# A change to a kernel

A Trainium2 kernel in Tile. Each change is traced through the code before it is run; then its result is given, and at the end why.

## The inputs

From the reference program:

~~~python
D_MODEL = 1024
BATCH = 1
SEQ = 1024
DEPTH = 1
PLE_DIM = 256
HEAD_DIM = 64
ATTN_WIDTH = D_MODEL // 2
ATTN_HEADS = ATTN_WIDTH // HEAD_DIM
SSM_WIDTH = D_MODEL - ATTN_WIDTH
SSM_GROUP = 16
SSM_GROUPS = SSM_WIDTH // SSM_GROUP
SSM_STATE = 64
MIX_WIDTH = ATTN_WIDTH + SSM_WIDTH
IN_WIDTH = 4 * ATTN_WIDTH + 2 * SSM_WIDTH
DILATED_CONFIGS = ((128, 1), (512, 4), (2048, 16))
BLOCK_Q = 128
EPS = 1e-6
DT_MIN = 1e-3
DT_MAX = 1e-1
kernel_name = "hymba_s5_longnet_hybrid"
_drawn_inputs = setup_inputs
def setup_inputs(seed: int = 0) -> dict:
    key = jax.random.key(seed)
    ks = jax.random.split(key, 24)
    f32 = jnp.float32
    nrm = lambda k, shape, scale: jax.random.normal(k, shape, f32) * scale
    x = nrm(ks[0], (BATCH, SEQ, D_MODEL), 1.0)
    p = nrm(ks[1], (DEPTH, BATCH, SEQ, PLE_DIM), 1.0)
    mix_norm = 1.0 + nrm(ks[2], (DEPTH, D_MODEL), 0.02)
    w_in = nrm(ks[3], (DEPTH, D_MODEL, IN_WIDTH), D_MODEL ** -0.5)
    q_norm = 1.0 + nrm(ks[4], (DEPTH, HEAD_DIM), 0.02)
    k_norm = 1.0 + nrm(ks[5], (DEPTH, HEAD_DIM), 0.02)
    n_idx = jnp.arange(SSM_STATE, dtype=f32)
    lambda_re = -0.5 + nrm(ks[6], (DEPTH, SSM_GROUPS, SSM_STATE), 0.01)
    lambda_im = math.pi * n_idx + nrm(ks[7], (DEPTH, SSM_GROUPS, SSM_STATE), 0.01)
    log_dt = jax.random.uniform(ks[8], (DEPTH, SSM_GROUPS), f32, math.log(DT_MIN), math.log(DT_MAX))
    b_re = nrm(ks[9], (DEPTH, SSM_GROUPS, SSM_STATE, SSM_GROUP), (2.0 * SSM_GROUP) ** -0.5)
    b_im = nrm(ks[10], (DEPTH, SSM_GROUPS, SSM_STATE, SSM_GROUP), (2.0 * SSM_GROUP) ** -0.5)
    c_re = nrm(ks[11], (DEPTH, SSM_GROUPS, SSM_GROUP, SSM_STATE), (2.0 * SSM_STATE) ** -0.5)
    c_im = nrm(ks[12], (DEPTH, SSM_GROUPS, SSM_GROUP, SSM_STATE), (2.0 * SSM_STATE) ** -0.5)
    d_skip = nrm(ks[13], (DEPTH, SSM_WIDTH), 1.0)
    w_glu = nrm(ks[14], (DEPTH, SSM_WIDTH, SSM_WIDTH), SSM_WIDTH ** -0.5)
    b_glu = nrm(ks[15], (DEPTH, SSM_WIDTH), 0.02)
    w_out = nrm(ks[16], (DEPTH, MIX_WIDTH, D_MODEL), MIX_WIDTH ** -0.5)
    ple_norm = 1.0 + nrm(ks[17], (DEPTH, D_MODEL), 0.02)
    w_ple_gate = nrm(ks[18], (DEPTH, D_MODEL, D_MODEL), D_MODEL ** -0.5)
    w_ple_proj = nrm(ks[19], (DEPTH, PLE_DIM, D_MODEL), PLE_DIM ** -0.5)
    return {"x": x, "p": p, "mix_norm": mix_norm, "w_in": w_in, "q_norm": q_norm,
            "k_norm": k_norm, "lambda_re": lambda_re, "lambda_im": lambda_im, "log_dt": log_dt,
            "b_re": b_re, "b_im": b_im, "c_re": c_re, "c_im": c_im, "d_skip": d_skip,
            "w_glu": w_glu, "b_glu": b_glu, "w_out": w_out, "ple_norm": ple_norm,
            "w_ple_gate": w_ple_gate, "w_ple_proj": w_ple_proj}
def setup_inputs(seed=0):
    import zlib
    import numpy as np
    out = dict(_drawn_inputs(seed))
    spreads = {}
    factors = {'mix_norm': 8.0,
     'q_norm': 8.0,
     'k_norm': 8.0,
     'lambda_re': 64.0,
     'lambda_im': 60.088,
     'log_dt': 60.4,
     'b_re': 64.0,
     'b_im': 64.0,
     'c_re': 64.0,
     'c_im': 64.0,
     'b_glu': 39.639,
     'ple_norm': 64.0,
     'p': 2.9,
     'w_ple_gate': 4.34,
     'w_ple_proj': 2.901}
    for name, (base, spread) in spreads.items():
        noise = np.random.default_rng([zlib.crc32(name.encode()), seed]).standard_normal(out[name].shape)
        drawn = base * np.exp(spread * noise) if base else spread * noise
        out[name] = __import__('jax').numpy.asarray(drawn.astype(out[name].dtype))
    for name, factor in factors.items():
        out[name] = (out[name] * factor).astype(out[name].dtype)
    return out
~~~

## The kernel

This version passes the check below. Parts that the changes do not touch are left out, as marked.

~~~python
import math
from contextlib import ExitStack
import numpy as np
import concourse.bass as bass
import concourse.tile as tile
from concourse import mybir
from concourse._compat import with_exitstack
F32 = mybir.dt.float32
F32R = mybir.dt.float32r
F16 = mybir.dt.float16
I32 = mybir.dt.int32
AF = mybir.ActivationFunctionType
OP = mybir.AluOpType
AX = mybir.AxisListType
BANKS = {"big": 2, "s": 3, "t": 2, "pv": 1}
PSUM = bass.MemoryType.PSUM
DRAM = bass.MemoryType.DRAM
AHEAD = 3000
RAWB = 2
P = 128
S = 1024
D = 1024
KT = 8
NB = 8
H = 8
G = 32
EPS = 1e-6
MAGIC = 12582912.0
PIO2 = (1.5703125, 4.837512969970703125e-4, 7.54978995489188216e-8)
LN2 = (0.693359375, -2.12194440e-4)
EXPC = (1.9875691500e-4, 1.3981999507e-3, 8.3334519073e-3, 4.1665795894e-2, 1.6666665459e-1, 5.0000001201e-1)
SINC = (-1.9515295891e-4, 8.3321608736e-3, -1.6666654611e-1)
COSC = (2.443315711809948e-5, -1.388731625493765e-3, 4.166664568298827e-2)
@with_exitstack
def hybrid_layer(ctx: ExitStack, tc: tile.TileContext, a: dict, dbg=None):
    nc = tc.nc
    V, A, Q, T = nc.vector, nc.scalar, nc.gpsimd, nc.tensor
    cp = ctx.enter_context(tc.tile_pool(name="cp", bufs=1))
    ps = ctx.enter_context(tc.tile_pool(name="ps", bufs=2, space=PSUM))
    dr = ctx.enter_context(tc.tile_pool(name="dr", bufs=1, space=DRAM))
    def bank(tag, name, shape=(P, 512)):
        return ps.tile(list(shape), F32, tag=tag, name=name, bufs=BANKS[tag])
    def const(name, shape, src):
        t = cp.tile(list(shape), F32, name=name)
        nc.sync.dma_start(t, src)
        return t
    def bcast_rows(ap, n):
        return ap.unsqueeze(0).to_broadcast([P, n])
    u_s = dr.tile([512, 8, P], F32, name="u_s")
    k_s = dr.tile([512, 240], F32, name="k_s")
    sg_s = dr.tile([512, S], F32, name="sg_s")
    sa_s = dr.tile([512, S], F32, name="sa_s")
    yg_s = dr.tile([512, S], F32, name="yg_s")
    h_s = dr.tile([D, S], F32, name="h_s")
    def mm3(o, lh, ll, rh, rl, first, last):
        T.matmul(o, lh, rh, start=first, stop=False)
        T.matmul(o, lh, rl, start=False, stop=False)
        T.matmul(o, ll, rh, start=False, stop=last)
    def rsqrt(pool, v, shape, tag):
        y = pool.tile(list(shape), I32, tag=tag + "y", name=tag + "y")
        t = pool.tile(list(shape), F32, tag=tag + "t", name=tag + "t")
        V.tensor_scalar(y, v.bitcast(I32), 1, None, op0=OP.logical_shift_right)
        V.tensor_scalar(y, y, -1.0, float(0x5F3759DF), op0=OP.mult, op1=OP.add)
        f = y.bitcast(F32)
        for _ in range(3):
            V.tensor_tensor(t, f, f, op=OP.mult)
            V.scalar_tensor_tensor(t, t, -0.5, v, op0=OP.mult, op1=OP.mult)
            V.scalar_tensor_tensor(f, t, 1.5, f, op0=OP.add, op1=OP.mult)
        return f
    mixn = const("mixn", [P, KT], a["mix_norm"])
    ident = cp.tile([P, P], F32, name="ident")
    wp = ctx.enter_context(tc.tile_pool(name="wp", bufs=4, side="right"))
    rp = ctx.enter_context(tc.tile_pool(name="rp", bufs=2, side="right"))
    ph1 = ExitStack()
    xp = ph1.enter_context(tc.tile_pool(name="xp", bufs=1, side="right"))
    kvp = ExitStack()
    vpool = kvp.enter_context(tc.tile_pool(name="vpool", bufs=1))
    sp = ExitStack()
    s1 = sp.enter_context(tc.tile_pool(name="s1", bufs=1))
    def load_w(pool, src, k, c0, tagp="w", gain=None, nbuf=8, norm=None):
        with tc.high_priority(offset=AHEAD):
            return load_w_(pool, src, k, c0, tagp, gain, nbuf, norm)
    def load_w_(pool, src, k, c0, tagp, gain, nbuf, norm):
        raw = wp.tile([P, 512], F32, tag="wr", name=f"{tagp}r{k}_{c0}", bufs=RAWB)
        nc.sync.dma_start(raw, src[k * P:(k + 1) * P, c0:c0 + 512])
        hi = pool.tile([P, 512], F32R, tag=tagp + "h", name=f"{tagp}h{k}_{c0}", bufs=nbuf)
        lo = pool.tile([P, 512], F32R, tag=tagp + "l", name=f"{tagp}l{k}_{c0}", bufs=nbuf)
        if norm is not None:
            A.activation(ev(f"fro{k}"), raw, AF.Square, scale=mixn[:, k:k + 1], accum_out=norm)
        if gain is None:
            A.activation(hi, raw, AF.Copy)
            (V if k % 2 else Q).tensor_tensor(lo, raw, hi.bitcast(F32), op=OP.subtract)
        else:
            A.activation(hi, raw, AF.Copy, scale=gain)
            V.scalar_tensor_tensor(lo, raw, gain, hi.bitcast(F32), op0=OP.mult, op1=OP.subtract)
        return hi, lo
    xh = [xp.tile([P, S], F32R, name=f"xh{k}") for k in range(KT)]
    xl = [xp.tile([P, S], F32R, name=f"xl{k}") for k in range(KT)]
    xrp = ExitStack()
    xq = xrp.enter_context(tc.tile_pool(name="xq", bufs=1, side="right"))
    ss = [xq.tile([P, S], F32, name=f"ss{j}") for j in range(2)]
    col = cp.tile([P, 3 * NB], F32, name="col")
    rcol, rsq_, vcol = col[:, 0:NB], col[:, NB:2 * NB], col[:, 2 * NB:3 * NB]
    rrow = xp.tile([P, S], F32, name="rrow")
    ones = cp.tile([P, P], F32, name="ones")
    V.memset(ones, 1.0)
    def stats(parts, name, out_col, out_row):
        t = bank("t", name + "c", (P, NB))
        for b in range(NB):
            for j, s_ in enumerate(parts):
                T.matmul(t[:, b:b + 1], s_[:, b * P:(b + 1) * P], ones[:, 0:1],
                         start=j == 0, stop=j == len(parts) - 1)
        V.tensor_scalar(vcol, t, 1.0 / D, EPS, op0=OP.mult, op1=OP.add)
        r = rsqrt(cp, vcol, [P, NB], "rs")
        V.tensor_copy(out_col, r)
        for n in range(2):
            m = bank("t", f"{name}r{n}")
            for b in range(4):
                T.matmul(m[:, b * P:(b + 1) * P], out_col[:, 4 * n + b:4 * n + b + 1].to_broadcast([P, P]),
                         ident, start=True, stop=True)
            V.tensor_copy(out_row[:, n * 512:(n + 1) * 512], m)
    wu = []
    acc = [bank(("big", "big", "s", "s", "s", "pv")[j], f"u{j}") for j in range(6)]
    for k in range(KT):
        xr = xq.tile([P, S], F32, tag="xr", name=f"xr{k}", bufs=4)
# ... lines 126 to 146 left out
        V.tensor_tensor(rsq_, rcol, rcol, op=OP.mult)
    xrp.close()
    def p16(name):
        return s1.tile([P, G, 16], F32, tag="p16", name=name, bufs=7)
    def par(name, shape, src):
        t = p16(name) if len(shape) == 3 else s1.tile(list(shape), F32, name=name)
        for hf in range(2):
            nc.sync.dma_start(t[hf * 64:(hf + 1) * 64], src)
        return t
    lre = par("lre", [P, G], a["lambda_re"])
    lim = par("lim", [P, G], a["lambda_im"])
    ldt = s1.tile([P, G], F32, name="ldt")
# ... lines 159 to 163 left out
    dsk = s1.tile([P, 4], F32, name="dsk")
    nc.sync.dma_start(dsk, a["d_skip"])
    eye16 = s1.tile([P, 16], F32, name="eye16")
    nc.sync.dma_start(eye16, a["eye16"])
    sgn = s1.tile([P, 1], F32, name="sgn")
# ... lines 169 to 171 left out
    def tmp(shape=(P, G), dt=F32, tag=None, bufs=12):
        cnt[0] += 1
        return s1.tile(list(shape), dt, tag=tag or "tmp", name=f"tmp{cnt[0]}", bufs=bufs)
    def named(n, shape=(P, G)):
        return s1.tile(list(shape), F32, name=n)
    def tt(o, x, y, op):
        V.tensor_tensor(o, x, y, op=op)
        return o
    def ts(o, x, s, op, s2_=None, op2=None):
        if op2 is None:
            V.tensor_scalar(o, x, s, None, op0=op)
        else:
            V.tensor_scalar(o, x, s, s2_, op0=op, op1=op2)
        return o
    def stt(o, x, s, y, op, op2):
        V.scalar_tensor_tensor(o, x, s, y, op0=op, op1=op2)
        return o
# ... lines 189 to 230 left out
    ev = ts(tmp(), od, -1.0, OP.mult, 1.0, OP.add)
# ... lines 232 to 262 left out
    def bc(x, n):
        return x.unsqueeze(2).to_broadcast([P, G, n])
    ba, bb = p16("ba"), p16("bb")
    w16 = p16("w16")
    Q.tensor_tensor(ba, bre, bc(scr, 16), op=OP.mult)
    tt(w16, bim, bc(sci, 16), OP.mult)
    tt(ba, ba, w16, OP.subtract)
    Q.tensor_tensor(bb, bim, bc(scr, 16), op=OP.mult)
# ... lines 271 to 280 left out
    ts(pb[64:128, :, 1], are[64:128], -1.0, OP.mult)
    def csq(ore, oim, xre, xim, norm=False):
        t = tt(tmp(), xim, xim, OP.mult)
        t2 = tt(tmp(), xre, xre, OP.mult)
        t3 = tt(tmp(), xre, xim, OP.mult)
# ... lines 286 to 340 left out
    def feat_tile(w, f, n, tag, name):
        o = bank(tag, name)
        c = slice(n * 512, (n + 1) * 512)
        for k in range(KT):
            mm3(o, w[k][0][:, f * P:(f + 1) * P], w[k][1][:, f * P:(f + 1) * P],
                xh[k][:, c], xl[k][:, c], k == 0, k == KT - 1)
        return o
    def ev(name, shape=(P, 512)):
        return rp.tile(list(shape), F32, tag="ev", name=name, bufs=4)
    def wa(name, shape, dt=F32):
        return rp.tile(list(shape), dt, tag="wa", name=name, bufs=2)
    def wb(name, shape, dt=F32):
        return rp.tile(list(shape), dt, tag="wb", name=name, bufs=2)
    for f in range(4):
        ust = [ev(f"ust{f}{e}", (P, 4, P)) for e in range(2)]
        for n in range(2):
            o = acc[2 * f + n] if f < 3 else feat_tile(wu, f, n, "big", f"u{f}{n}")
            v5 = "p (b c e h) -> p e c b h"
            ov, rv = (t_.rearrange(v5, b=4, c=4, e=2) for t_ in (o, rrow[:, n * 512:(n + 1) * 512]))
            for e in range(2):
              with tc.high_priority(offset=AHEAD):
                V.tensor_tensor(ust[e][:, :, n * 64:(n + 1) * 64].rearrange("p c (b h) -> p c b h", b=4),
                                ov[:, e], rv[:, e], op=OP.mult)
        for e in range(2):
            nc.sync.dma_start(u_s[f * P:(f + 1) * P, 4 * e:4 * e + 4], ust[e])
    s2 = sp.enter_context(tc.tile_pool(name="s2", bufs=2))
    kz = s1.tile([P, 240], F32, name="kz")
    bm = [s1.tile([P, 4, 64], F32, name=f"bm{j}") for j in range(2)]
    Q.memset(kz, 0.0)
    for j in range(2):
        Q.memset(bm[j], 0.0)
    def q4(name, shape=(P, 4, P), tag="tt", bufs=4):
        return s2.tile(list(shape), F32, tag=tag, name=name, bufs=bufs)
    def over_l(x, n):
        return x.unsqueeze(3).to_broadcast([P, 4, n, 16])
    def over_c(x, n):
        return x.unsqueeze(2).to_broadcast([P, 4, n, 16])
    for f in range(4):
        ut = s2.tile([P, 8, P], F32, tag="ut", name=f"ut{f}", bufs=1)
        wt = s2.tile([P, 8, P], F32, tag="wt", name=f"wt{f}", bufs=1)
        ygt = [wa(f"ygt{f}{e}", (P, 4, 8, 16)) for e in range(2)]
        fr = slice(f * P, (f + 1) * P)
        for jr in range(8):
            nc.sync.dma_start(ut[16 * jr:16 * jr + 16], u_s[fr, jr, :].rearrange("(g c) k -> c g k", c=16))
        gts, cps = [], []
        kp = bank("s", f"kp{f}")
        for h2 in range(2):
            gs = slice(8 * f + 4 * h2, 8 * f + 4 * h2 + 4)
            nm = f"_{f}{h2}"
            g = q4("g" + nm, (P, 4, 8, 16), "g", 1)
            w = q4("gw" + nm, (P, 4, 9, 16), "cw", 1)
            Q.tensor_tensor(g, over_l(pa[:, gs, 0:8], 8), over_c(ba[:, gs], 8), op=OP.mult)
            tt(w[:, :, 0:8], over_l(pb[:, gs, 0:8], 8), over_c(bb[:, gs], 8), OP.mult)
            tt(g, g, w[:, :, 0:8], OP.add)
            cpw = q4("cp" + nm, (P, 4, 9, 16), "cp", 3)
            w = q4("cw" + nm, (P, 4, 9, 16), "cw", 1)
            Q.tensor_tensor(cpw, over_l(pa[:, gs], 9), over_c(cre[:, gs], 9), op=OP.mult)
            tt(w, over_l(pb[:, gs], 9), over_c(cim[:, gs], 9), OP.mult)
            tt(cpw, cpw, w, OP.add)
            cps.append(cpw)
            for j in range(4):
                A.activation(bm[h2][:, j, 16 * j:16 * j + 16], g[:, j, 0, :], AF.Copy)
            for j in range(4):
                T.matmul(kp[64 * h2:64 * h2 + 64, 0:P], bm[h2][:, j, :],
                         cpw[:, j, 0:8, :].rearrange("p l c -> p (l c)"), start=j == 0, stop=j == 3)
            gp = bank("s", "gp" + nm)
            for j in range(4):
                T.transpose(gp[:, j * P:(j + 1) * P], g[:, j].rearrange("p l c -> p (l c)"), ident)
            gt = q4("gt" + nm, (P, 4, P), "gt", 2)
            A.activation(gt, gp.rearrange("p (g s) -> p g s", g=4), AF.Copy)
            gts.append(gt)
        stt(kz[:, 112:128], eye16, dsk[:, f:f + 1], kp[:, 0:16], OP.mult, OP.add)
        A.activation(kz[:, 128:240], kp[:, 16:P], AF.Copy)
        nc.sync.dma_start(k_s[fr], kz)
        for jr in range(8):
            nc.sync.dma_start(wt[16 * jr:16 * jr + 16],
                              k_s[fr, 16 * jr:16 * jr + P].rearrange("(g c) f -> c g f", c=16))
        for h2 in range(2):
            g0 = 8 * f + 4 * h2
            gs = slice(g0, g0 + 4)
            nm = f"_{f}{h2}"
            gt, cpw, uth, wth = gts[h2], cps[h2], ut[:, 4 * h2:4 * h2 + 4], wt[:, 4 * h2:4 * h2 + 4]
            ec, es = q4("ec" + nm, tag="e", bufs=2), q4("es" + nm, tag="e", bufs=2)
            def hi_(x):
                return x[:, gs].unsqueeze(3).to_broadcast([P, 4, 8, 16])
            def lo_(x):
                return x[:, gs].unsqueeze(2).to_broadcast([P, 4, 8, 16])
            def v4(x):
                return x.rearrange("p g (a b) -> p g a b", b=16)
# ... lines 430 to 469 left out
        for e in range(2):
            yt = bank("s", f"yt{f}{e}")
            for c in range(4):
                T.transpose(yt[:, c * P:(c + 1) * P],
                            ygt[1 - e][:, 3 - c].rearrange("p g c -> p (g c)"), ident)
            yo = wb(f"yo{f}{e}", (P, 8, 4, 16))
            A.activation(yo.rearrange("p b c h -> p c b h"),
                         yt.rearrange("p (c b h) -> p c b h", c=4, b=8), AF.Copy)
            nc.sync.dma_start(
                yg_s[fr].rearrange("p (b c e h) -> p b c e h", b=8, c=4, e=2)[:, :, :, e, :], yo)
    sp.close()
    for c0, dst in ((2560, sg_s), (1536, sa_s)):
        w = [load_w(wp, a["w_in"], k, c0) for k in range(KT)]
        for f in range(4):
            for n in range(2):
                o = feat_tile(w, f, n, "big", f"g{c0}{f}{n}")
                gt_ = ev(f"gate{c0}{f}{n}")
                with tc.high_priority(offset=AHEAD):
                    V.tensor_tensor(gt_, o, rrow[:, n * 512:(n + 1) * 512], op=OP.mult)
                    A.activation(gt_, gt_, AF.Silu)
                nc.sync.dma_start(dst[f * P:(f + 1) * P, n * 512:(n + 1) * 512], gt_)
    def tok_tile(w, b, name):
        o = bank("big", name)
        for k in range(KT):
            c = slice(b * P, (b + 1) * P)
            mm3(o, xh[k][:, c], xl[k][:, c], w[k][0], w[k][1], k == 0, k == KT - 1)
        return o
    vv = vpool.tile([P, NB, H, 2, 64], F16, name="vv")
    sc_ = cp.tile([P, 12 + NB], F32, name="vscale")
    fro, sv, isv, rv = sc_[:, 0:8], sc_[:, 8:9], sc_[:, 9:10], sc_[:, 12:12 + NB]
    w = [load_w(wp, a["w_in"], k, 1024, norm=fro[:, k:k + 1]) for k in range(KT)]
    with tc.high_priority(offset=AHEAD):
        V.tensor_reduce(sc_[:, 10:11], fro, axis=AX.X, op=OP.add)
        fp = bank("t", "fp", (P, 1))
        T.matmul(fp, ones, sc_[:, 10:11], start=True, stop=True)
        V.tensor_copy(sc_[:, 11:12], fp)
        sr = rsqrt(cp, sc_[:, 11:12], [P, 1], "vs")
        ts(sv, sr, 1024.0, OP.mult)
        V.reciprocal(isv, sv)
# ... lines 509 to 515 left out
    at = kvp.enter_context(tc.tile_pool(name="at", bufs=1))
    qh = [at.tile([P, 4, S], F16, name=f"qh{j}") for j in range(2)]
    ql = [at.tile([P, 4, S], F16, name=f"ql{j}") for j in range(2)]
    ks = [at.tile([P, 4, S], F16, name=f"ks{j}") for j in range(2)]
    vc = at.tile([P, 4, H, 2, 64], F16, name="vc")
    for b in range(4):
        for c in range(4):
            nc.sync.dma_start(vc[32 * b:32 * b + 32, c], vv[32 * c:32 * c + 32, b])
    gq = const("gq", [P, 64], bcast_rows(a["q_norm"], 64))
    gk = const("gk", [P, 64], bcast_rows(a["k_norm"], 64))
    gc = cp.tile([P, 8], F32, name="gc")
    for hf in range(2):
        nc.sync.dma_start(gc[hf * 64:(hf + 1) * 64, 0:1], a["q_norm"].unsqueeze(1))
        nc.sync.dma_start(gc[hf * 64:(hf + 1) * 64, 1:2], a["k_norm"].unsqueeze(1))
    stt(gq, gq, 0.125, gk, OP.mult, OP.mult)
    gm, ngm, igm, gn = gc[:, 2:3], gc[:, 3:4], gc[:, 4:5], gc[:, 5:6]
    V.tensor_reduce(gm, gq, axis=AX.X, op=OP.max)
    ts(gq, gq, -1.0, OP.mult)
    V.tensor_reduce(ngm, gq, axis=AX.X, op=OP.max)
    tt(gm, gm, ngm, OP.max)
    ts(gm, gm, 1.0, OP.max)
    ts(ngm, gm, -1.0, OP.mult)
    V.reciprocal(igm, gm)
    stt(gn, gc[:, 0:1], 0.125, gc[:, 1:2], OP.mult, OP.mult)
    tt(gn, gn, igm, OP.mult)
    mask = const("mask", [P, 4 * P + 7 * 32], a["mask"])
    ts(mask, mask, igm, OP.mult)
    for which, c0 in (("q", 0), ("k", 512)):
        w = [load_w(wp, a["w_in"], k, c0) for k in range(KT)]
        for bp in range(4):
            ms = rp.tile([P, 2, 8], F32, tag="ms", name=f"ms{which}{bp}")
# ... lines 547 to 561 left out
            for b in (2 * bp, 2 * bp + 1):
                for hg in range(2):
# ... lines 564 to 574 left out
                    if which == "q":
                        A.activation(qh[hg][:, :, c], t3, AF.Copy, scale=gn)
                        stt(ql[hg][:, :, c], t3, gn, qh[hg][:, :, c], OP.mult, OP.subtract)
                    else:
                        A.activation(ks[hg][:, :, c], t3, AF.Copy)
                        tt(ks[hg][64:128, :, c], t3[64:128], ks[hg][64:128, :, c], OP.subtract)
    ph1.close()
    mp = ctx.enter_context(tc.tile_pool(name="mp", bufs=16, side="right"))
    def page(name, dt=F32R):
        return mp.tile([P, S], dt, tag="pg", name=name, bufs=16)
    ph2 = ExitStack()
    b2 = ph2.enter_context(tc.tile_pool(name="b2", bufs=2))
    mixh, mixl = {}, {}
    def ld(name):
        return ev(name)
    def split(hi, lo, src):
        A.activation(hi, src, AF.Copy)
        Q.tensor_tensor(lo, src, hi.bitcast(F32), op=OP.subtract)
# ... lines 593 to 604 left out
    for f in range(4):
        mixh[4 + f], mixl[4 + f] = page(f"msh{f}"), page(f"msl{f}")
        for n in range(2):
# ... lines 608 to 619 left out
            split(mixh[4 + f][:, c], mixl[4 + f][:, c], y)
    def mdense(b, n):
        return mask[:, (3 - b) * P:(3 - b + n) * P]
    def mfar(b):
        return mask[:, 4 * P + (7 - b) * 32:4 * P + (7 - b) * 32 + P]
    dense_kb = {0: (0, 1), 1: (0, 2), 2: (0, 3), 3: (0, 4), 4: (3, 5), 5: (4, 6), 6: (4, 7), 7: (4, 8)}
    def b2t(tag, name, shape, bufs, dt=F32):
        return b2.tile(list(shape), dt, tag=tag, name=name, bufs=bufs)
    def flipped(name, src):
        n = len(src)
        tp = bank("t", f"pt{name}")
        for j, x in enumerate(src):
            T.transpose(tp[:, j * P:(j + 1) * P], x, ident)
        t3 = tp.rearrange("p (j t) -> p j t", j=4)[:, 0:n]
        pt = wb(f"pts{name}", (P, 2, 4, P), F16)
        A.activation(pt[:, 0, 0:n], t3, AF.Copy)
        tt(pt[:, 1, 0:n], t3, pt[:, 0, 0:n], OP.subtract)
        return pt
    for pr in range(4):
        mixh[pr], mixl[pr] = page(f"mah{pr}"), page(f"mal{pr}")
        atok = [wa(f"atok{pr}{n}", (P, 4, P)) for n in range(2)]
        for hd in (2 * pr, 2 * pr + 1):
            hg, hj = divmod(hd, 4)
            qh_, ql_, ks_ = qh[hg][:, hj], ql[hg][:, hj], ks[hg][:, hj]
            st = b2t("st", f"st{hd}", (P, 40), 2)
            mx, mf, dn, df = (st[:, 8 * j:8 * j + 8] for j in range(4))
            pv = bank("pv", f"pv{hd}").rearrange("p (b d) -> p b d", d=64)
            first = True
            def row_max(b, out, sc, msk, acc_):
                V.tensor_tensor_reduce(out, sc, msk, 1.0, -3e38, op0=OP.add, op1=OP.max, accum_out=acc_[:, b:b + 1])
            for half in range(2):
                bs = range(4 * half, 4 * half + 4)
                if half:
                    far = bank("s", f"far{hd}")
                    for b in bs:
                        for qq, st_ in ((qh_, True), (ql_, False)):
                            for c in range(4):
                                T.matmul(far[32 * c:32 * c + 32, (b - 4) * P:(b - 3) * P],
                                         qq[:, b * P + 32 * c:b * P + 32 * c + 32],
                                         ks_[:, 0:512].rearrange("p (b q) -> p b q", q=P)[:, :, 32 * c:32 * c + 32],
                                         start=st_, stop=not st_, tile_position=(0, 32 * c))
                    pf = b2t("pf", f"pf{hd}", (P, 4, P), 1)
                    for b in bs:
                        row_max(b, pf[:, b - 4], far[:, (b - 4) * P:(b - 3) * P], mfar(b), mf)
                pieces = []
                for b in bs:
                    k0, k1 = dense_kb[b]
                    wd = (k1 - k0) * P
                    prb = b2t("prb", f"p{hd}{b}", (P, 512), 4)
                    sc = bank("s", f"sc{hd}{b}")
                    T.matmul(sc[:, 0:wd], qh_[:, b * P:(b + 1) * P], ks_[:, k0 * P:k1 * P], start=True, stop=False)
                    T.matmul(sc[:, 0:wd], ql_[:, b * P:(b + 1) * P], ks_[:, k0 * P:k1 * P], start=False, stop=True)
                    row_max(b, prb[:, 0:wd], sc[:, 0:wd], mdense(k1 - k0 - 1, k1 - k0), mx)
                    bc_ = slice(b, b + 1)
                    if half:
                        ts(mx[:, bc_], mx[:, bc_], mf[:, bc_], OP.max, ngm, OP.mult)
                        A.activation(pf[:, b - 4], pf[:, b - 4], AF.Exp, bias=mx[:, bc_], scale=gm,
                                     accum_out=df[:, bc_])
                    else:
                        ts(mx[:, bc_], mx[:, bc_], ngm, OP.mult)
                    A.activation(prb[:, 0:wd], prb[:, 0:wd], AF.Exp, bias=mx[:, bc_], scale=gm, accum_out=dn[:, bc_])
                    pieces += [(b, kb, prb[:, (kb - k0) * P:(kb - k0 + 1) * P]) for kb in range(k0, k1)]
                for i0 in range(0, len(pieces), 4):
                    grp = pieces[i0:i0 + 4]
                    pt = flipped(f"{hd}{half}{i0}", [x for _, _, x in grp])
                    for j, (b, kb, _) in enumerate(grp):
                        for lp, lv in ((0, 0), (0, 1), (1, 0)):
                            T.matmul(pv[:, b, :], pt[:, lp, j, :], vv[:, kb, hd, lv, :], start=first, stop=False)
                            first = False
                if half:
                    pt = flipped(f"{hd}far", [pf[:, j] for j in range(4)])
                    for b in bs:
                        for lp, lv in ((0, 0), (0, 1), (1, 0)):
                            for c in range(4):
                                T.matmul(pv[32 * c:32 * c + 32, b, :], pt[:, lp, b - 4, 32 * c:32 * c + 32],
                                         vc[:, c, hd, lv, :], start=False, stop=b == 7 and lp == 1, tile_position=(0, 32 * c))
            tt(dn[:, 4:8], dn[:, 4:8], df[:, 4:8], OP.add)
            V.reciprocal(dn, dn)
            ts(dn, dn, isv, OP.mult)
            for n in range(2):
                bsl = slice(4 * n, 4 * n + 4)
                tt(atok[n][:, :, 64 * (hd % 2):64 * (hd % 2) + 64], pv[:, bsl],
                   dn[:, bsl].unsqueeze(2).to_broadcast([P, 4, 64]), OP.mult)
        for n in range(2):
# ... lines 704 to 710 left out
            split(mixh[pr][:, c], mixl[pr][:, c], gl)
    def out_proj(part, ks4, src, scale, done):
        for sec in range(2):
            w = {k: load_w(wp, a["w_out"], k, sec * 512) for k in ks4}
# ... lines 715 to 726 left out
    def spill(f, n, c, xr):
        nc.sync.dma_start(h_s[f * P:(f + 1) * P, c], xr)
    out_proj("s", (4, 5, 6, 7), a["x"], 0.5, spill)
    ph2.close()
    kvp.close()
    hp = ctx.enter_context(tc.tile_pool(name="hp", bufs=1))
    ss = [hp.tile([P, S], F32, name=f"ss{j}b") for j in range(2)]
    plen = const("plen", [P, KT], a["ple_norm"])
    hh_ = [hp.tile([P, S], F32R, name=f"hh{k}") for k in range(KT)]
    hl_ = [hp.tile([P, S], F32R, name=f"hl{k}") for k in range(KT)]
    def finish(f, n, c, xr):
        A.activation(hh_[f][:, c], xr, AF.Copy)
        tt(hl_[f][:, c], xr, hh_[f].bitcast(F32)[:, c], OP.subtract)
        if f < 2:
            A.activation(ss[f][:, c], xr, AF.Square)
        else:
            A.activation(xr, xr, AF.Square)
            Q.tensor_tensor(ss[f % 2][:, c], ss[f % 2][:, c], xr, op=OP.add)
    out_proj("a", (0, 1, 2, 3), h_s, 1.0, finish)
    rrow = hp.tile([P, S], F32, name="rrow2")
# ... lines 747 to 777 left out
def _tokens(x):
    f = x.shape[1]
    y = np.asarray(x).reshape(8, 16, 2, 4, f)[:, :, ::-1, ::-1, :]
    return np.ascontiguousarray(y.transpose(4, 0, 3, 2, 1).reshape(f, S))
def _untokens(y):
    f = y.shape[0]
    x = np.asarray(y).reshape(f, 8, 4, 2, 16).transpose(1, 4, 3, 2, 0)[:, :, ::-1, ::-1, :]
    return np.ascontiguousarray(x.reshape(S, f))
def _mask():
    pos = np.arange(P)
    c, e, h = 3 - pos // 32, 1 - (pos % 32) // 16, pos % 16
    off = 8 * h + 4 * e + c
    neg = np.float32(-3e38)
    def lnn(dl):
        n = ((dl >= 0) & (dl <= 128)).astype(int) + ((dl >= 0) & (dl % 4 == 0) & (dl <= 512)) \
            + ((dl >= 0) & (dl % 16 == 0) & (dl <= 2048))
        return np.where(n > 0, np.log(np.maximum(n, 1)), neg).astype(np.float32)
    m = np.zeros((P, 4 * P + 7 * 32), np.float32)
    for i, d in enumerate((3, 2, 1, 0)):
        m[:, i * P:(i + 1) * P] = lnn(off[:, None] + 128 * d - off[None, :])
    s = np.arange(32)
    e2, h2 = 1 - s // 16, s % 16
    for i, d in enumerate((7, 6, 5, 4, 3, 2, 1)):
        k = (8 * h2 + 4 * e2)[None, :] + c[:, None]
        m[:, 4 * P + i * 32:4 * P + (i + 1) * 32] = neg if d == 1 else lnn(off[:, None] + 128 * d - k)
    return m
def _layout(inputs):
    i = {k: np.asarray(v) for k, v in inputs.items()}
    c = np.ascontiguousarray
    def cols(v):
        return c(v.reshape(-1, P).T)
    return {
        "x": _tokens(i["x"][0]),
        "p": _tokens(i["p"][0, 0]),
        "mix_norm": cols(i["mix_norm"][0]),
        "ple_norm": cols(i["ple_norm"][0]),
        "b_glu": cols(i["b_glu"][0]),
        "w_in": c(i["w_in"][0]),
        "w_glu": c(i["w_glu"][0]),
        "w_out": c(i["w_out"][0]),
        "w_ple_gate": c(i["w_ple_gate"][0]),
# ... lines 819 to 830 left out
        "eye16": c(np.tile(np.eye(16, dtype=np.float32), (8, 1))),
        "mask": _mask(),
    }
def kernel(**inputs):
# ... lines 835 to 838 left out
    for name, v in _layout(inputs).items():
        arrays[f"in_{name}"] = v
        aps[name] = nc.dram_tensor(f"in_{name}", v.shape, mybir.dt.from_np(v.dtype), kind="ExternalInput").ap()
    aps["out"] = nc.dram_tensor("out_t", (D, S), F32, kind="ExternalOutput").ap()
# ... lines 843 to 847 left out
~~~

## The check

Each version is built for the chip and then run in the instruction-level simulator with its race detector on. The run must end, and the outputs must be finite and agree with the reference within bounds. A version can fail by a data race, a semaphore race, a deadlock, NaN or inf, wrong values, a read of memory that it has not written, or a refusal by the build. The simulator fills memory that was never written with NaN and refuses most reads of bytes that still belong to an earlier tile. Tile gives a tile its slot at its first write; tiles of one tag take their slots in the order in which the code first writes them, while other ready work may be reordered; a deadlock over slots is found when the kernel is built. The race detector takes semaphore waits and drains, with what follows from them, as order. Queue order serves between TensorE's matmuls and transposes, except in the row-tile case below; on another engine it does not order a compute instruction's write after an earlier compute instruction's read, whatever the distance. It also counts as data races, when nothing orders them, two engines on one PSUM bank and 32-partition quadrant, reads included; two matmuls from different row tiles of one tiling mode into one bank and quadrant; and two Pool instructions in which different Q7 cores both read or both write the same 16 partitions, the cores being counted from each operand's start partition. A wait on an engine's compute instruction covers its earlier compute instructions. Most reads of SBUF or PSUM bytes last written under another tensor's name are refused, padding included.

## Change 1, to the kernel above

~~~diff
--- before.py
+++ after.py
@@ -16,7 +16,9 @@
 PSUM = bass.MemoryType.PSUM
 DRAM = bass.MemoryType.DRAM
 AHEAD = 3000
-RAWB = 2
+RAW = (3, 2)
+PB = (2, 2, 3)
+SB = (2, 2, 1, 1, 4, 4, 2, 4)
 P = 128
 S = 1024
 D = 1024
@@ -46,7 +48,7 @@
         return t
     def bcast_rows(ap, n):
         return ap.unsqueeze(0).to_broadcast([P, n])
-    u_s = dr.tile([512, 8, P], F32, name="u_s")
+    u_s = dr.tile([4, 8, P, P], F32, name="u_s")
     k_s = dr.tile([512, 240], F32, name="k_s")
     sg_s = dr.tile([512, S], F32, name="sg_s")
     sa_s = dr.tile([512, S], F32, name="sa_s")
@@ -67,21 +69,22 @@
             V.scalar_tensor_tensor(t, t, -0.5, v, op0=OP.mult, op1=OP.mult)
             V.scalar_tensor_tensor(f, t, 1.5, f, op0=OP.add, op1=OP.mult)
         return f
-    mixn = const("mixn", [P, KT], a["mix_norm"])
     ident = cp.tile([P, P], F32, name="ident")
     wp = ctx.enter_context(tc.tile_pool(name="wp", bufs=4, side="right"))
     rp = ctx.enter_context(tc.tile_pool(name="rp", bufs=2, side="right"))
     ph1 = ExitStack()
+    wbp = ph1.enter_context(tc.tile_pool(name="wbp", bufs=2, side="right"))
+    rawp = [ph1.enter_context(tc.tile_pool(name="raw1", bufs=RAW[0], side="right"))]
     xp = ph1.enter_context(tc.tile_pool(name="xp", bufs=1, side="right"))
-    kvp = ExitStack()
-    vpool = kvp.enter_context(tc.tile_pool(name="vpool", bufs=1))
+    mixn = xp.tile([P, KT], F32, name="mixn")
+    nc.sync.dma_start(mixn, a["mix_norm"])
     sp = ExitStack()
     s1 = sp.enter_context(tc.tile_pool(name="s1", bufs=1))
     def load_w(pool, src, k, c0, tagp="w", gain=None, nbuf=8, norm=None):
         with tc.high_priority(offset=AHEAD):
             return load_w_(pool, src, k, c0, tagp, gain, nbuf, norm)
     def load_w_(pool, src, k, c0, tagp, gain, nbuf, norm):
-        raw = wp.tile([P, 512], F32, tag="wr", name=f"{tagp}r{k}_{c0}", bufs=RAWB)
+        raw = rawp[0].tile([P, 512], F32, tag="wr", name=f"{tagp}r{k}_{c0}")
         nc.sync.dma_start(raw, src[k * P:(k + 1) * P, c0:c0 + 512])
         hi = pool.tile([P, 512], F32R, tag=tagp + "h", name=f"{tagp}h{k}_{c0}", bufs=nbuf)
         lo = pool.tile([P, 512], F32R, tag=tagp + "l", name=f"{tagp}l{k}_{c0}", bufs=nbuf)
@@ -102,13 +105,13 @@
     col = cp.tile([P, 3 * NB], F32, name="col")
     rcol, rsq_, vcol = col[:, 0:NB], col[:, NB:2 * NB], col[:, 2 * NB:3 * NB]
     rrow = xp.tile([P, S], F32, name="rrow")
-    ones = cp.tile([P, P], F32, name="ones")
+    ones = cp.tile([P, 1], F32, name="ones")
     V.memset(ones, 1.0)
     def stats(parts, name, out_col, out_row):
         t = bank("t", name + "c", (P, NB))
         for b in range(NB):
             for j, s_ in enumerate(parts):
-                T.matmul(t[:, b:b + 1], s_[:, b * P:(b + 1) * P], ones[:, 0:1],
+                T.matmul(t[:, b:b + 1], s_[:, b * P:(b + 1) * P], ones,
                          start=j == 0, stop=j == len(parts) - 1)
         V.tensor_scalar(vcol, t, 1.0 / D, EPS, op0=OP.mult, op1=OP.add)
         r = rsqrt(cp, vcol, [P, NB], "rs")
@@ -350,7 +353,7 @@
     def wa(name, shape, dt=F32):
         return rp.tile(list(shape), dt, tag="wa", name=name, bufs=2)
     def wb(name, shape, dt=F32):
-        return rp.tile(list(shape), dt, tag="wb", name=name, bufs=2)
+        return wbp.tile(list(shape), dt, tag="wb", name=name, bufs=2)
     for f in range(4):
         ust = [ev(f"ust{f}{e}", (P, 4, P)) for e in range(2)]
         for n in range(2):
@@ -362,38 +365,34 @@
                 V.tensor_tensor(ust[e][:, :, n * 64:(n + 1) * 64].rearrange("p c (b h) -> p c b h", b=4),
                                 ov[:, e], rv[:, e], op=OP.mult)
         for e in range(2):
-            nc.sync.dma_start(u_s[f * P:(f + 1) * P, 4 * e:4 * e + 4], ust[e])
+            nc.sync.dma_start(u_s[f, 4 * e:4 * e + 4].rearrange("j p k -> p j k"), ust[e])
     s2 = sp.enter_context(tc.tile_pool(name="s2", bufs=2))
     kz = s1.tile([P, 240], F32, name="kz")
     bm = [s1.tile([P, 4, 64], F32, name=f"bm{j}") for j in range(2)]
     Q.memset(kz, 0.0)
     for j in range(2):
         Q.memset(bm[j], 0.0)
-    def q4(name, shape=(P, 4, P), tag="tt", bufs=4):
+    def q4(name, shape=(P, 4, P), tag="tt", bufs=SB[7]):
         return s2.tile(list(shape), F32, tag=tag, name=name, bufs=bufs)
     def over_l(x, n):
         return x.unsqueeze(3).to_broadcast([P, 4, n, 16])
     def over_c(x, n):
         return x.unsqueeze(2).to_broadcast([P, 4, n, 16])
-    for f in range(4):
-        ut = s2.tile([P, 8, P], F32, tag="ut", name=f"ut{f}", bufs=1)
-        wt = s2.tile([P, 8, P], F32, tag="wt", name=f"wt{f}", bufs=1)
-        ygt = [wa(f"ygt{f}{e}", (P, 4, 8, 16)) for e in range(2)]
+    def ssm_kernels(f):
+        wt = s2.tile([P, 8, P], F32, tag="wt", name=f"wt{f}", bufs=SB[1])
         fr = slice(f * P, (f + 1) * P)
-        for jr in range(8):
-            nc.sync.dma_start(ut[16 * jr:16 * jr + 16], u_s[fr, jr, :].rearrange("(g c) k -> c g k", c=16))
         gts, cps = [], []
-        kp = bank("s", f"kp{f}")
+        kp = bank("pv", f"kp{f}")
         for h2 in range(2):
             gs = slice(8 * f + 4 * h2, 8 * f + 4 * h2 + 4)
             nm = f"_{f}{h2}"
-            g = q4("g" + nm, (P, 4, 8, 16), "g", 1)
-            w = q4("gw" + nm, (P, 4, 9, 16), "cw", 1)
+            g = q4("g" + nm, (P, 4, 8, 16), "g", SB[2])
+            w = q4("gw" + nm, (P, 4, 9, 16), "cw", SB[3])
             Q.tensor_tensor(g, over_l(pa[:, gs, 0:8], 8), over_c(ba[:, gs], 8), op=OP.mult)
             tt(w[:, :, 0:8], over_l(pb[:, gs, 0:8], 8), over_c(bb[:, gs], 8), OP.mult)
             tt(g, g, w[:, :, 0:8], OP.add)
-            cpw = q4("cp" + nm, (P, 4, 9, 16), "cp", 3)
-            w = q4("cw" + nm, (P, 4, 9, 16), "cw", 1)
+            cpw = q4("cp" + nm, (P, 4, 9, 16), "cp", SB[4])
+            w = q4("cw" + nm, (P, 4, 9, 16), "cw", SB[3])
             Q.tensor_tensor(cpw, over_l(pa[:, gs], 9), over_c(cre[:, gs], 9), op=OP.mult)
             tt(w, over_l(pb[:, gs], 9), over_c(cim[:, gs], 9), OP.mult)
             tt(cpw, cpw, w, OP.add)
@@ -403,10 +402,10 @@
             for j in range(4):
                 T.matmul(kp[64 * h2:64 * h2 + 64, 0:P], bm[h2][:, j, :],
                          cpw[:, j, 0:8, :].rearrange("p l c -> p (l c)"), start=j == 0, stop=j == 3)
-            gp = bank("s", "gp" + nm)
+            gp = bank("t", "gp" + nm)
             for j in range(4):
                 T.transpose(gp[:, j * P:(j + 1) * P], g[:, j].rearrange("p l c -> p (l c)"), ident)
-            gt = q4("gt" + nm, (P, 4, P), "gt", 2)
+            gt = q4("gt" + nm, (P, 4, P), "gt", SB[5])
             A.activation(gt, gp.rearrange("p (g s) -> p g s", g=4), AF.Copy)
             gts.append(gt)
         stt(kz[:, 112:128], eye16, dsk[:, f:f + 1], kp[:, 0:16], OP.mult, OP.add)
@@ -415,12 +414,18 @@
         for jr in range(8):
             nc.sync.dma_start(wt[16 * jr:16 * jr + 16],
                               k_s[fr, 16 * jr:16 * jr + P].rearrange("(g c) f -> c g f", c=16))
+        return gts, cps, wt
+    def ssm_states(f, gts, cps, wt):
+        fr = slice(f * P, (f + 1) * P)
+        ut = s2.tile([P, 8, P], F32, tag="ut", name=f"ut{f}", bufs=SB[0])
+        nc.sync.dma_start(ut.rearrange("p g k -> p (g k)"), u_s[f].rearrange("j (c g) k -> (j c) (g k)", g=8))
+        ygt = [wa(f"ygt{f}{e}", (P, 4, 8, 16)) for e in range(2)]
         for h2 in range(2):
             g0 = 8 * f + 4 * h2
             gs = slice(g0, g0 + 4)
             nm = f"_{f}{h2}"
             gt, cpw, uth, wth = gts[h2], cps[h2], ut[:, 4 * h2:4 * h2 + 4], wt[:, 4 * h2:4 * h2 + 4]
-            ec, es = q4("ec" + nm, tag="e", bufs=2), q4("es" + nm, tag="e", bufs=2)
+            ec, es = q4("ec" + nm, tag="e", bufs=SB[6]), q4("es" + nm, tag="e", bufs=SB[6])
             def hi_(x):
                 return x[:, gs].unsqueeze(3).to_broadcast([P, 4, 8, 16])
             def lo_(x):
@@ -477,6 +482,11 @@
                          yt.rearrange("p (c b h) -> p c b h", c=4, b=8), AF.Copy)
             nc.sync.dma_start(
                 yg_s[fr].rearrange("p (b c e h) -> p b c e h", b=8, c=4, e=2)[:, :, :, e, :], yo)
+    ker = ssm_kernels(0)
+    for f in range(4):
+        nxt = ssm_kernels(f + 1) if f < 3 else None
+        ssm_states(f, *ker)
+        ker = nxt
     sp.close()
     for c0, dst in ((2560, sg_s), (1536, sa_s)):
         w = [load_w(wp, a["w_in"], k, c0) for k in range(KT)]
@@ -488,6 +498,8 @@
                     V.tensor_tensor(gt_, o, rrow[:, n * 512:(n + 1) * 512], op=OP.mult)
                     A.activation(gt_, gt_, AF.Silu)
                 nc.sync.dma_start(dst[f * P:(f + 1) * P, n * 512:(n + 1) * 512], gt_)
+    kvp = ExitStack()
+    vpool = kvp.enter_context(tc.tile_pool(name="vpool", bufs=1))
     def tok_tile(w, b, name):
         o = bank("big", name)
         for k in range(KT):
@@ -501,7 +513,7 @@
     with tc.high_priority(offset=AHEAD):
         V.tensor_reduce(sc_[:, 10:11], fro, axis=AX.X, op=OP.add)
         fp = bank("t", "fp", (P, 1))
-        T.matmul(fp, ones, sc_[:, 10:11], start=True, stop=True)
+        T.matmul(fp, ones.to_broadcast([P, P]), sc_[:, 10:11], start=True, stop=True)
         V.tensor_copy(sc_[:, 11:12], fp)
         sr = rsqrt(cp, sc_[:, 11:12], [P, 1], "vs")
         ts(sv, sr, 1024.0, OP.mult)
@@ -521,8 +533,9 @@
     for b in range(4):
         for c in range(4):
             nc.sync.dma_start(vc[32 * b:32 * b + 32, c], vv[32 * c:32 * c + 32, b])
-    gq = const("gq", [P, 64], bcast_rows(a["q_norm"], 64))
-    gk = const("gk", [P, 64], bcast_rows(a["k_norm"], 64))
+    gq, gk = ev("gq", (P, 64)), ev("gk", (P, 64))
+    nc.sync.dma_start(gq, bcast_rows(a["q_norm"], 64))
+    nc.sync.dma_start(gk, bcast_rows(a["k_norm"], 64))
     gc = cp.tile([P, 8], F32, name="gc")
     for hf in range(2):
         nc.sync.dma_start(gc[hf * 64:(hf + 1) * 64, 0:1], a["q_norm"].unsqueeze(1))
@@ -536,10 +549,10 @@
     ts(gm, gm, 1.0, OP.max)
     ts(ngm, gm, -1.0, OP.mult)
     V.reciprocal(igm, gm)
-    stt(gn, gc[:, 0:1], 0.125, gc[:, 1:2], OP.mult, OP.mult)
+    stt(gn, gc[:, 0:1], -0.125, gc[:, 1:2], OP.mult, OP.mult)
     tt(gn, gn, igm, OP.mult)
     mask = const("mask", [P, 4 * P + 7 * 32], a["mask"])
-    ts(mask, mask, igm, OP.mult)
+    ts(mask, mask, igm, OP.mult, -1.0, OP.mult)
     for which, c0 in (("q", 0), ("k", 512)):
         w = [load_w(wp, a["w_in"], k, c0) for k in range(KT)]
         for bp in range(4):
@@ -579,6 +592,7 @@
                         A.activation(ks[hg][:, :, c], t3, AF.Copy)
                         tt(ks[hg][64:128, :, c], t3[64:128], ks[hg][64:128, :, c], OP.subtract)
     ph1.close()
+    rawp[0] = ctx.enter_context(tc.tile_pool(name="raw2", bufs=RAW[1], side="right"))
     mp = ctx.enter_context(tc.tile_pool(name="mp", bufs=16, side="right"))
     def page(name, dt=F32R):
         return mp.tile([P, S], dt, tag="pg", name=name, bufs=16)
@@ -623,32 +637,29 @@
     def mfar(b):
         return mask[:, 4 * P + (7 - b) * 32:4 * P + (7 - b) * 32 + P]
     dense_kb = {0: (0, 1), 1: (0, 2), 2: (0, 3), 3: (0, 4), 4: (3, 5), 5: (4, 6), 6: (4, 7), 7: (4, 8)}
+    HE = V
+    LE = (Q, Q, Q, Q, Q, Q, Q, Q)
     def b2t(tag, name, shape, bufs, dt=F32):
         return b2.tile(list(shape), dt, tag=tag, name=name, bufs=bufs)
-    def flipped(name, src):
-        n = len(src)
-        tp = bank("t", f"pt{name}")
-        for j, x in enumerate(src):
-            T.transpose(tp[:, j * P:(j + 1) * P], x, ident)
-        t3 = tp.rearrange("p (j t) -> p j t", j=4)[:, 0:n]
-        pt = wb(f"pts{name}", (P, 2, 4, P), F16)
-        A.activation(pt[:, 0, 0:n], t3, AF.Copy)
-        tt(pt[:, 1, 0:n], t3, pt[:, 0, 0:n], OP.subtract)
-        return pt
     for pr in range(4):
         mixh[pr], mixl[pr] = page(f"mah{pr}"), page(f"mal{pr}")
         atok = [wa(f"atok{pr}{n}", (P, 4, P)) for n in range(2)]
         for hd in (2 * pr, 2 * pr + 1):
             hg, hj = divmod(hd, 4)
             qh_, ql_, ks_ = qh[hg][:, hj], ql[hg][:, hj], ks[hg][:, hj]
-            st = b2t("st", f"st{hd}", (P, 40), 2)
-            mx, mf, dn, df = (st[:, 8 * j:8 * j + 8] for j in range(4))
+            st = b2t("st", f"st{hd}", (P, 24), 2)
+            mx, mf, dn = (st[:, 8 * j:8 * j + 8] for j in range(3))
             pv = bank("pv", f"pv{hd}").rearrange("p (b d) -> p b d", d=64)
             first = True
-            def row_max(b, out, sc, msk, acc_):
-                V.tensor_tensor_reduce(out, sc, msk, 1.0, -3e38, op0=OP.add, op1=OP.max, accum_out=acc_[:, b:b + 1])
+            def row_min(b, out, sc, msk, init, acc_):
+                V.tensor_tensor_reduce(out, sc, msk, gm, init, op0=OP.add, op1=OP.min, accum_out=acc_[:, b:b + 1])
             for half in range(2):
                 bs = range(4 * half, 4 * half + 4)
+                nf = half
+                prb, parts, flip = {}, {}, {}
+                for b in bs:
+                    k0, k1 = dense_kb[b]
+                    prb[b] = b2t("prb", f"p{hd}{b}", (P, 5, P), PB[0])
                 if half:
                     far = bank("s", f"far{hd}")
                     for b in bs:
@@ -658,42 +669,36 @@
                                          qq[:, b * P + 32 * c:b * P + 32 * c + 32],
                                          ks_[:, 0:512].rearrange("p (b q) -> p b q", q=P)[:, :, 32 * c:32 * c + 32],
                                          start=st_, stop=not st_, tile_position=(0, 32 * c))
-                    pf = b2t("pf", f"pf{hd}", (P, 4, P), 1)
                     for b in bs:
-                        row_max(b, pf[:, b - 4], far[:, (b - 4) * P:(b - 3) * P], mfar(b), mf)
-                pieces = []
+                        row_min(b, prb[b][:, 0], far[:, (b - 4) * P:(b - 3) * P], mfar(b), 3.3e38, mf)
                 for b in bs:
                     k0, k1 = dense_kb[b]
-                    wd = (k1 - k0) * P
-                    prb = b2t("prb", f"p{hd}{b}", (P, 512), 4)
+                    n = k1 - k0
+                    nt = n + nf
                     sc = bank("s", f"sc{hd}{b}")
-                    T.matmul(sc[:, 0:wd], qh_[:, b * P:(b + 1) * P], ks_[:, k0 * P:k1 * P], start=True, stop=False)
-                    T.matmul(sc[:, 0:wd], ql_[:, b * P:(b + 1) * P], ks_[:, k0 * P:k1 * P], start=False, stop=True)
-                    row_max(b, prb[:, 0:wd], sc[:, 0:wd], mdense(k1 - k0 - 1, k1 - k0), mx)
+                    T.matmul(sc[:, 0:n * P], qh_[:, b * P:(b + 1) * P], ks_[:, k0 * P:k1 * P], start=True, stop=False)
+                    T.matmul(sc[:, 0:n * P], ql_[:, b * P:(b + 1) * P], ks_[:, k0 * P:k1 * P], start=False, stop=True)
                     bc_ = slice(b, b + 1)
+                    row_min(b, prb[b][:, nf:nt].rearrange("p a b -> p (a b)"), sc[:, 0:n * P], mdense(n - 1, n),
+                            mf[:, bc_] if half else 3.3e38, mx)
+                    pb_ = prb[b][:, 0:nt]
+                    A.activation(pb_, pb_, AF.Exp, bias=mx[:, bc_], scale=-1.0, accum_out=dn[:, bc_])
+                    hl = b2t("hl", f"hl{hd}{b}", (P, 10, P), PB[1], F16)
+                    HE.tensor_copy(hl[:, 0:nt], pb_)
+                    LE[b].tensor_tensor(hl[:, nt:2 * nt], pb_, hl[:, 0:nt], op=OP.subtract)
+                    pt = b2t("pt", f"pt{hd}{b}", (P, 10, P), PB[2], F16)
+                    nc.sync.dma_start(pt[:, 0:2 * nt], hl[:, 0:2 * nt], transpose=True)
+                    for j in range(n):
+                        for lp, lv in ((0, 0), (0, 1), (1, 0)):
+                            T.matmul(pv[:, b, :], pt[:, j + nf + nt * lp, :], vv[:, k0 + j, hd, lv, :], start=first,
+                                     stop=False)
+                            first = False
                     if half:
-                        ts(mx[:, bc_], mx[:, bc_], mf[:, bc_], OP.max, ngm, OP.mult)
-                        A.activation(pf[:, b - 4], pf[:, b - 4], AF.Exp, bias=mx[:, bc_], scale=gm,
-                                     accum_out=df[:, bc_])
-                    else:
-                        ts(mx[:, bc_], mx[:, bc_], ngm, OP.mult)
-                    A.activation(prb[:, 0:wd], prb[:, 0:wd], AF.Exp, bias=mx[:, bc_], scale=gm, accum_out=dn[:, bc_])
-                    pieces += [(b, kb, prb[:, (kb - k0) * P:(kb - k0 + 1) * P]) for kb in range(k0, k1)]
-                for i0 in range(0, len(pieces), 4):
-                    grp = pieces[i0:i0 + 4]
-                    pt = flipped(f"{hd}{half}{i0}", [x for _, _, x in grp])
-                    for j, (b, kb, _) in enumerate(grp):
-                        for lp, lv in ((0, 0), (0, 1), (1, 0)):
-                            T.matmul(pv[:, b, :], pt[:, lp, j, :], vv[:, kb, hd, lv, :], start=first, stop=False)
-                            first = False
-                if half:
-                    pt = flipped(f"{hd}far", [pf[:, j] for j in range(4)])
-                    for b in bs:
                         for lp, lv in ((0, 0), (0, 1), (1, 0)):
                             for c in range(4):
-                                T.matmul(pv[32 * c:32 * c + 32, b, :], pt[:, lp, b - 4, 32 * c:32 * c + 32],
-                                         vc[:, c, hd, lv, :], start=False, stop=b == 7 and lp == 1, tile_position=(0, 32 * c))
-            tt(dn[:, 4:8], dn[:, 4:8], df[:, 4:8], OP.add)
+                                T.matmul(pv[32 * c:32 * c + 32, b, :], pt[:, nt * lp, 32 * c:32 * c + 32],
+                                         vc[:, c, hd, lv, :], start=False, stop=b == 7 and lp == 1,
+                                         tile_position=(0, 32 * c))
             V.reciprocal(dn, dn)
             ts(dn, dn, isv, OP.mult)
             for n in range(2):
@@ -731,7 +736,8 @@
     kvp.close()
     hp = ctx.enter_context(tc.tile_pool(name="hp", bufs=1))
     ss = [hp.tile([P, S], F32, name=f"ss{j}b") for j in range(2)]
-    plen = const("plen", [P, KT], a["ple_norm"])
+    plen = hp.tile([P, KT], F32, name="plen")
+    nc.sync.dma_start(plen, a["ple_norm"])
     hh_ = [hp.tile([P, S], F32R, name=f"hh{k}") for k in range(KT)]
     hl_ = [hp.tile([P, S], F32R, name=f"hl{k}") for k in range(KT)]
     def finish(f, n, c, xr):
@@ -783,6 +789,10 @@
     f = y.shape[0]
     x = np.asarray(y).reshape(f, 8, 4, 2, 16).transpose(1, 4, 3, 2, 0)[:, :, ::-1, ::-1, :]
     return np.ascontiguousarray(x.reshape(S, f))
+def _w_in_columns():
+    n = np.arange(3072)
+    n[2048:2560] = n[2048:2560].reshape(4, 8, 16).transpose(0, 2, 1).reshape(512)
+    return n
 def _mask():
     pos = np.arange(P)
     c, e, h = 3 - pos // 32, 1 - (pos % 32) // 16, pos % 16
@@ -812,7 +822,7 @@
         "mix_norm": cols(i["mix_norm"][0]),
         "ple_norm": cols(i["ple_norm"][0]),
         "b_glu": cols(i["b_glu"][0]),
-        "w_in": c(i["w_in"][0]),
+        "w_in": c(i["w_in"][0][:, _w_in_columns()]),
         "w_glu": c(i["w_glu"][0]),
         "w_out": c(i["w_out"][0]),
         "w_ple_gate": c(i["w_ple_gate"][0]),
~~~

### Trace

1. The diff, in order.
- Constants: `RAW`, `PB`, `SB` replace `RAWB`.
- `u_s` becomes [4,8,128,128].
- Pools: `wbp`, `raw1` and `mixn` (in `xp`) go under `ph1`; `vpool` opens after `sp.close()`; `wr` raws come from `rawp[0]`.
- `ones` becomes [P,1], and the `fp` matmul broadcasts it.
- SSM loop: split into `ssm_kernels` and `ssm_states`, software-pipelined by one. `kp` moves to bank tag `pv`, `gp` to `t`; `ut` is loaded by one DMA.
- `gq` and `gk` become `ev` tiles; `gn` and `mask` change sign.
- `raw2` opens after `ph1.close()`.
- Attention: min instead of max; dense and far share a `prb` tile; DMA transposes replace `flipped`; new tags `hl` and `pt`.
- `plen` moves to `hp`; the `w_in` columns 2048:2560 are permuted on the host.

2. Does the new `u_s` layout still deliver the same `ut`? Write: `u_s[f, 4e:4e+4]` as p j k, from `ust[e]` [128,4,128]; shapes match. Read: `"j (c g) k -> (j c) (g k)"`, g=8. The j stride is 16384 and the c stride 8·128=1024; 16·1024=16384, so (j c) merges, and (g k) is a contiguous 1024. Partition 16j+c, block g receives row c·8+g. The permutation puts original column g·16+c at c·8+g: for c=0, g=1, new position 1 holds original 16. The old read took row g·16+c to the same place. The last row, c=15, g=7, is 127 in both. Only 2048:2560 moves; q, k, v and both gates do not. The `k_s` rows and `dsk` keep (g c) order. The values are the same.

3. Do the pipelined SSM slots close? Order: K0, K1, S0, K2, S1, K3, S2, S3. `cp` takes two per kernel call: K0 and K1 fill four slots, and K2's first write needs S0's release, which precedes it in code. `gt` counts the same way. `wt` has two: K2 follows S0. `ut` needs one per S call and has two. `g` and `cw` have one each; `gw` is last read by `tt(g, g, ...)` before the next `cw` write, and `g` is last read by the transposes and `bm` copies of its own h2. `kz` is rewritten after its DMA to `k_s`, an order that Tile tracks. No cycle.

4. PSUM in that section: `pv` has one bank, used by `acc[5]`, evacuated at f=2, n=1 before K0 in code; then `kp0` to `kp3`, each read before the next. The two halves of `kp` write quadrants 0-1 and 2-3, so one `start` does not clear the other's bits (the Trainium skill's PSUM page: clearing is per bank and quadrants written). V and ACT both read `kp`; Tile serialises same-bank accesses. `t` holds `gp` in two slots, each freed by its `gt` copy. Lines 430 to 469 are left out.

5. Pool lifetimes. The right stack is wp, rp, wbp, raw1, xp, xq; `xrp` closes first, then `ph1` closes xp, raw1, wbp. All printed `wb` calls left (`yo`) come before that; whether left-out lines 593-619 or 704-710 call `wb` is not visible. `mixn`'s printed use (norm) precedes `ph1.close()`. `load_w` for `w_out` takes `raw2`, opened before it. On the left, `sp` closes before `kvp` opens.

6. Space in the SSM phase: ut +4096, wt +4096, cp +2304, gt +4096, raw +2048 = 16640; `vv` gives back 16384 and `ones`, `gq`, `gk` and `plen` about 1000. The net is slightly smaller, so it fits where the old version fitted.

7. Space in attention, visible bytes: wp 32768, ev 8192, wa 4096, ms 128, raw2 4096, mp 65536, vv 16384, at 57344, b2 (prb 5120 + hl 5120 + pt 7680 + st 192) 18112, cp about 3840. The total is about 210496, against about 208 KiB, which leaves about 2.3 KB. The old b2 was 10560 and `wb` 4096, and `ones`, `gq`, `gk` and `plen` give back about 1000, so growth is about 2.4 KB. Unprinted tags in rp or b2 could matter; the full total cannot be formed.

8. Does `prb` with two slots deadlock in half 1? The far loop first-writes `prb[4..7]` ahead of the dense loop. `prb[4]` and `prb[5]` take the slots; far `row_min(6)` needs `prb[4]` released. That needs dense `row_min(4)`, Exp, the copy and the Q subtract, none of which reads anything of block 6. Slots come at first write and other ready work may pass, so V can run dense 4 first. Bank `s`: far, sc4, sc5 fill three; sc6 needs sc4's release, which needs only `prb[4]`. `far` stays held until block 7, after `prb[5]` frees. `hl` (2) is freed by its DMA and `pt` (3) by its `pv` matmuls. No circular wait.

9. Signs. `gn` is negative, so sc = -score/gm; mask' = -mask/gm, 3e38/gm where masked. With the scale operand `gm`, (sc+mask')·gm = -(score+mask); masked entries are about 3e38, under fp32 max. The minimum starts at 3.3e38, or at `mf` in half 1. An all-masked far row gives `mf` about 3e38, and dense then lowers it. Exp(-x+mx) is at most 1, with masked entries 0 and no inf. `dn` accumulates dense plus far in one pass, so dropping `df` loses nothing. `gm` and `mf` are both fp32 pointer scalars, which the Trainium skill's VectorE page allows together; only `sc` is a PSUM tensor input.

10. Indices: nt is 1 to 4 in half 0, and 3, 3, 4, 5 in half 1. At b=7 `hl[:,0:10]` fits; V writes 0:5, Q writes 5:10, so the DMA reads only written blocks. `pt[j+nf+nt*lp]` for j=3, lp=1: 3+1+5=9. Far uses 0 and nt. `prb[:,0:nt]` is fully written by far plus dense. Q touches SBUF only, whole partitions from 0.

11. Transposes: fp16, 128 partitions, SBUF destination, issued from SP: the DMA page's constraints hold. All are on one queue, so there are no two streams. Whether the builder takes 3-D operands as block-wise transposes cannot be seen; the shapes [128,2nt,128] on both sides fit that reading.

12. `pv`: the only `start` is b=0's first matmul over all quadrants; other columns find clear bits and overwrite, then far adds. Per b the order is dense then far; the last stop is b=7, lp=1. The bank is evacuated afterwards.

13. `ones.to_broadcast` as stationary resembles the `out_col` broadcast and gives the same sum. `gq` and `gk` take `ev` slots (256 of 2048 bytes) with printed last reads soon after.

14. Weighing: no certain fault was found. The riskiest new access is far `row_min` into `prb[6]` with two slots, closed by step 8's independence of block 4. Residual risk lies in attention space and the 3-D transpose. The forecast is a pass.

Verdict before the run: it passes the check (chance of passing: 72 in 100).

### Result

The version passed the check.

## Why change 1 passed

A near version was refused by the build:

~~~text
ValueError: Not enough space for pool "s2" with 49.25 kb per partition, max_allocated=0 in MemoryType.SB. There was 38.09375 kb per partition left
  Pool allocated at kernel.py:371
  line 854, in kernel: hybrid_layer(tc, aps)
~~~

From that version to this one:

~~~diff
--- before.py
+++ after.py
@@ -79,6 +79,4 @@
     mixn = xp.tile([P, KT], F32, name="mixn")
     nc.sync.dma_start(mixn, a["mix_norm"])
-    kvp = ExitStack()
-    vpool = kvp.enter_context(tc.tile_pool(name="vpool", bufs=1))
     sp = ExitStack()
     s1 = sp.enter_context(tc.tile_pool(name="s1", bufs=1))
@@ -385,5 +383,5 @@
         fr = slice(f * P, (f + 1) * P)
         gts, cps = [], []
-        kp = bank("s", f"kp{f}")
+        kp = bank("pv", f"kp{f}")
         for h2 in range(2):
             gs = slice(8 * f + 4 * h2, 8 * f + 4 * h2 + 4)
@@ -405,5 +403,5 @@
                 T.matmul(kp[64 * h2:64 * h2 + 64, 0:P], bm[h2][:, j, :],
                          cpw[:, j, 0:8, :].rearrange("p l c -> p (l c)"), start=j == 0, stop=j == 3)
-            gp = bank("s", "gp" + nm)
+            gp = bank("t", "gp" + nm)
             for j in range(4):
                 T.transpose(gp[:, j * P:(j + 1) * P], g[:, j].rearrange("p l c -> p (l c)"), ident)
@@ -501,4 +499,6 @@
                     A.activation(gt_, gt_, AF.Silu)
                 nc.sync.dma_start(dst[f * P:(f + 1) * P, n * 512:(n + 1) * 512], gt_)
+    kvp = ExitStack()
+    vpool = kvp.enter_context(tc.tile_pool(name="vpool", bufs=1))
     def tok_tile(w, b, name):
         o = bank("big", name)
~~~

The place that the message names is `s2`, opened while the right-side pools, `cp` and `s1` are live. From `SB`: `ut` 2 × 4 KiB, `wt` 2 × 4, `g` 2, `cw` 2.25, `cp` 4 × 2.25 = 9, `gt` 4 × 2 = 8, `e` 2 × 2 = 4, `tt` 4 × 2 = 8. The sum is 49.25 KiB, the message's figure. Before the change it was 35, so the growth is 14.25 KiB.

In the near version `vpool` is opened before `s1`. Its `vv`, `[P, NB, H, 2, 64]` in F16, takes 8·8·2·64·2 = 16384 bytes, 16 KiB, for the whole SSM phase. The message leaves 38.09375 KiB, 11.15625 too little.

Here `vpool` is opened after `sp.close()`, when `s1` and `s2` are gone and before `vv` is written. That leaves 54.09375 KiB for `s2`, 4.84375 to spare. The `kp` and `gp` bank changes touch PSUM and have no part in an SBUF refusal.

The deciding rule is the builder's, from the message: a pool must fit beside every pool still open. The near version gave no program to run.

On a chip. No chip run of this version is shown, and a pass in the simulator leaves that open.

The trace in hindsight. The forecast was right. Step 6 decided it: 14592 bytes for `s2` plus 2048 for `raw1` is 16640, set against 16384 from `vv` and about 1000 more. That recounts, and so do the attention sum 210496 and the growth of about 2.4 KB in step 7. Step 14 ranked `prb` above the SSM space, though the near run shows that moving `vpool` decides the build. Step 11 rested on a guess about 3-D transposes, and steps 4, 5 and 7 on left-out lines. The pass settles for this build that attention fits, that no slot cycle exists and that the transposes are accepted.

To carry over. When a change adds buffers to a phase's pool and moves another pool's opening, add up each tag's slots times bytes for the phase, and check which pools are still open across it, including ones whose tiles are written only later.
